# A change to a kernel

A Trainium2 kernel in Tile. Each change is traced through the code before it is run; then its result is given, and at the end why.

## The inputs

From the reference program:

~~~python
D_MODEL = 1024
BATCH = 1
SEQ = 1024
DEPTH = 1
DEC_BATCH = 8
DEC_SEQ = 8
PAST_LEN = 4096
PAGE_SIZE = 128
HEAD_DIM = 64
CONV_WIDTH = 3
A_WIDTH = D_MODEL // 4
B_HEADS = (3 * D_MODEL // 8) // HEAD_DIM
C_Q_HEADS = (3 * D_MODEL // 8) // HEAD_DIM
C_KV_HEADS = C_Q_HEADS // 3
B_WIDTH = B_HEADS * HEAD_DIM
C_WIDTH = C_Q_HEADS * HEAD_DIM
C_KV_WIDTH = C_KV_HEADS * HEAD_DIM
MIX_WIDTH = A_WIDTH + B_WIDTH + C_WIDTH
IN_WIDTH = 3 * A_WIDTH + 3 * B_WIDTH + C_WIDTH + 2 * C_KV_WIDTH
DILATIONS = ((128, 1), (512, 4), (2048, 16))
B_WINDOW_MAX = 2048
C_WINDOW = 128
BLOCK = 128
D_FF = -(-8 * D_MODEL // (3 * 256)) * 256
EPS = 1e-6
ATTN_SCALE = HEAD_DIM ** -0.5
kernel_name = "hybrid_conv_dilated_swa_decoder_step"
_drawn_inputs = setup_inputs
def setup_inputs(seed: int = 0) -> dict:
    key = jax.random.key(seed)
    ks = iter(jax.random.split(key, 32))
    nrm = lambda shape, scale=1.0: jax.random.normal(next(ks), shape, jnp.float32) * scale
    wb = min(B_WINDOW_MAX, PAST_LEN)
    wc = min(C_WINDOW, PAST_LEN)
    return {
        "x_prompt": nrm((BATCH, SEQ, D_MODEL)),
        "x_sample": nrm((DEC_BATCH, DEC_SEQ, D_MODEL)),
        "state_conv": nrm((DEPTH, DEC_BATCH, CONV_WIDTH - 1, A_WIDTH)),
        "cache_b_k": nrm((DEPTH, DEC_BATCH, wb, B_HEADS, HEAD_DIM)),
        "cache_b_v": nrm((DEPTH, DEC_BATCH, wb, B_HEADS, HEAD_DIM)),
        "cache_c_k": nrm((DEPTH, DEC_BATCH, wc, C_KV_HEADS, HEAD_DIM)),
        "cache_c_v": nrm((DEPTH, DEC_BATCH, wc, C_KV_HEADS, HEAD_DIM)),
        "c_prompt": nrm((BATCH, D_MODEL)),
        "c_sample": nrm((DEC_BATCH, D_MODEL)),
        "w_mod": nrm((DEPTH, D_MODEL, 6 * D_MODEL), 0.5 * D_MODEL ** -0.5),
        "b_mod": nrm((DEPTH, 6 * D_MODEL), 0.02),
        "norm_mix": 1.0 + nrm((DEPTH, D_MODEL), 0.02),
        "norm_ffn": 1.0 + nrm((DEPTH, D_MODEL), 0.02),
        "w_in": nrm((DEPTH, D_MODEL, IN_WIDTH), D_MODEL ** -0.5),
        "conv_w": nrm((DEPTH, CONV_WIDTH, A_WIDTH), CONV_WIDTH ** -0.5),
        "sinks": nrm((DEPTH, C_Q_HEADS)),
        "w_out": nrm((DEPTH, MIX_WIDTH, D_MODEL), MIX_WIDTH ** -0.5),
        "w_gate_up": nrm((DEPTH, D_MODEL, 2 * D_FF), D_MODEL ** -0.5),
        "w_down": nrm((DEPTH, D_FF, D_MODEL), D_FF ** -0.5),
        "norm_final": 1.0 + nrm((D_MODEL,), 0.02),
    }
def setup_inputs(seed=0):
    import zlib
    import numpy as np
    out = dict(_drawn_inputs(seed))
    spreads = {}
    factors = {'norm_ffn': 8.0, 'sinks': 8.0, 'norm_final': 2.833}
    for name, (base, spread) in spreads.items():
        noise = np.random.default_rng([zlib.crc32(name.encode()), seed]).standard_normal(out[name].shape)
        drawn = base * np.exp(spread * noise) if base else spread * noise
        out[name] = __import__('jax').numpy.asarray(drawn.astype(out[name].dtype))
    for name, factor in factors.items():
        out[name] = (out[name] * factor).astype(out[name].dtype)
    return out
~~~

## The kernel

This version passes the check below. Parts that the changes do not touch are left out, as marked.

~~~python
from contextlib import ExitStack
import numpy as np
import concourse.bass as bass
import concourse.tile as tile
from concourse import mybir
F32 = mybir.dt.float32
F32R = mybir.dt.float32r
AF = mybir.ActivationFunctionType
OP = mybir.AluOpType
PSUM = bass.MemoryType.PSUM
D = 1024
KC = 8
SEQ = 1024
NS = 64
T = SEQ + NS
DB = 8
DS = 8
WB = 2048
MRAW = 16
ORDER0 = "x0 m0 w0 x1 x2 m1 x3 x4 m2 w1 x5 x6 m3 x7 w2 m4 m5 m6 m7".split()
EARLY = 3
SHB = "toto"
SQ_AFTER = ((0,), (1,), (2,), (3,), (4,), (5,), (6,), (7,))
RSTD_AFTER = 7
RSTD_P = 0
RAWB = 5
SPB = 4
HRAW = 7
SMB = 2
PTB = 1
MODN = (1, 1, 2, 0, 1, 1, 0, 1, 1, 2, 2, 2)
MOD2 = 0
NPRE = 2
UB = 1
NEARLY = 1
SILU = True
FADD = ("gggggggg", "gggggggg", "vvvvvvvv")
FPOOL = ((1, 3, 5, 7), (1, 3, 5, 7), (2, 5, 7))
NADD = tuple("gggggggg")
NSUB = tuple("gggggggg")
NPRI = 0
MERGE = (0,) * 16
# ... lines 43 to 45 left out
DFF = 2816
NFF = DFF // 128
EPS = 1e-6
BIG = 1.0e30
GRP = ((0, 366), (366, 366), (732, 356))
NB = 10
CONV_C = ((), (), ())
CONV_B = ((), (), (0, 1))
FF_GROUPS = ((0, 4), (20, 2), (4, 4), (8, 4), (12, 4), (16, 4))
def build(nc, tc, d):
    st = tc.tile_pool
    with st(name="const", bufs=1) as cst, st(name="rows", bufs=1) as rows, \
            st(name="act", bufs=1) as actp, st(name="stream", bufs=1) as stream, \
            st(name="psum", bufs=1, space=PSUM) as psum:
        _build(nc, tc, d, cst, rows, actp, stream, psum)
def _build(nc, tc, d, cst, rows, actp, stream, psum):
    V, S, G, PE, SP = nc.vector, nc.scalar, nc.gpsimd, nc.tensor, nc.sync
    state = {"n": 0, "copies": [], "sub": SUB1, "nb": 0}
    start = ExitStack()
    stp = start.enter_context(tc.tile_pool(name="start", bufs=1))
    def ps_tile(tag):
        bufs = {"g": 3, "s": 2, "t": 2, "o": 1}[tag]
        return psum.tile([128, 512], F32, tag=tag, bufs=bufs, name="ps_" + tag)
    def row(name):
        return rows.tile([128, T], F32, tag="row", bufs=10, name=name)
    def act_tile():
        return actp.tile([128, 2, KC, 366], F32R, tag="act", bufs=3, name="act")
    def halves(raw, cols, pool, tag, bufs, sub, sp=None):
        if sp is None:
            sp = pool.tile([128, 2, 512], F32R, tag=tag, bufs=bufs, name=tag)
        S.activation(sp[:, 0, :cols], raw[:, :cols], AF.Copy)
        sub.tensor_tensor(sp[:, 1, :cols], raw[:, :cols], sp[:, 0, :cols].bitcast(F32), op=OP.subtract)
        return sp
    def load(src, cols=512, pool=None, tag="wraw", bufs=RAWB):
        raw = (pool or stream).tile([128, 512], F32, tag=tag, bufs=bufs, name=tag)
        SP.dma_start(raw[:, :cols], src)
        return raw
    def split(src, sp=None):
        state["n"] += 1
        return halves(load(src), 512, stream, "wsp", SPB, G if state["n"] % state["sub"] == 0 else V, sp)
    def next_copy(after):
        if state["copies"]:
            with tc.issue_after(after.ins):
                dst, src = state["copies"].pop(0)
                S.dma_start(dst, src)
# ... lines 91 to 102 left out
    cT = stp.tile([128, KC, 9], F32, name="cT")
    S.dma_start(cT, d["cT"])
    sel = cst.tile([128, 9], F32, name="sel")
    S.dma_start(sel, d["sel"])
    ident = cst.tile([128, 128], F32, name="ident")
# ... lines 108 to 110 left out
    def mod_load(t, pool, bufs, tag="mraw"):
        mraw[t] = [load(d["wmod"][t, q], 512, pool, tag, bufs) for q in range(4)]
    biasT = cst.tile([128, 48], F32, name="biasT")
    G.dma_start(biasT, d["bT"])
    gT = cst.tile([128, 24], F32, name="gT")
    G.dma_start(gT, d["gT"])
    convw = cst.tile([128, 2, 3], F32, name="convw")
    G.dma_start(convw, d["convw"])
    sinkB = cst.tile([128, 6], F32, name="sinkB")
    G.dma_start(sinkB, d["sinkB"])
    sinkS = cst.tile([128, 3], F32, name="sinkS")
    G.dma_start(sinkS, d["sinkS"])
    ones = cst.tile([128, 1], F32, name="ones")
# ... lines 124 to 128 left out
    MOD = cst.tile([128, 48, 9], F32, name="MOD")
    csil = cst.tile([128, KC, 32], F32, name="csil")
    V.memset(csil, 0.0)
    S.activation(csil[:, :, 0:9], cT, AF.Silu)
    smp = {}
    for n in ("kc", "vc", "qc0", "qc1", "qc2", "k0", "q0", "v0", "k1", "q1", "v1", "k2", "q2", "v2"):
        smp[n] = cst.tile([128, NS], F32, name="smp_" + n)
    mixS = cst.tile([128, 8, NS], F32, name="mixS")
    mixs = [mixS[:, i, :] for i in range(8)]
    def bc(ap):
        return ap.to_broadcast([128, DB, DS])
    def bi(ap):
        return ap.rearrange("p (b i) -> p b i", b=DB)
    def modb(blk):
        return MOD[:, blk, 1:9][:, :, None].to_broadcast([128, DB, DS])
    MOD_TILES = [(8 + 2 * k, 9 + 2 * k) for k in range(4)] + [(2 * k, 1 + 2 * k) for k in range(4)] + \
                [(16 + 2 * k, 17 + 2 * k) for k in range(4)] + \
                [(24 + k, 32 + k) for k in range(8)] + [(40 + 2 * k, 41 + 2 * k) for k in range(4)]
    def mod_tile(t, bank="g"):
        ps = ps_tile(bank)
        raws = mraw.pop(t)
        first = None
        for k in range(2):
            for q in (3, 2, 1, 0):
                with tc.issue_after(first.ins) if first is not None else ExitStack():
                    ins = PE.matmul(ps[32 * q:32 * q + 32, :256], lhsT=csil[:, 2 * q + k, :],
                                    rhs=raws[q][:, k * 256:k * 256 + 256], start=(k == 0), stop=(k == 1))
                first = first or ins
        mod_out(t, ps, 128, ps)
    def mod_out(t, ps, m, ps2):
        ev = cst.tile([128, 256], F32, tag="modev", bufs=1, name="modev")
# ... lines 160 to 163 left out
        for j, blk in enumerate(MOD_TILES[t]):
# ... lines 165 to 169 left out
            else:
                V.tensor_scalar(MOD[:, blk, :], ps2[:, 256 + j * 16:265 + j * 16], biasT[:, blk:blk + 1], None,
                                op0=OP.add)
    def mm3(ps, sp, kcs, a, n, koff=0, first=True, last=True, acol=None):
        m = len(kcs)
        for j, (wk, ak) in enumerate(kcs):
            w_hi, w_lo = sp(0, wk), sp(1, wk)
            PE.matmul(ps[:, :n], lhsT=w_hi, rhs=a(0, ak), start=first and j == 0, stop=False)
            PE.matmul(ps[:, :n], lhsT=w_hi, rhs=a(1, ak), start=False, stop=False)
            PE.matmul(ps[:, :n], lhsT=w_lo, rhs=a(0, ak), start=False, stop=last and j == m - 1)
    def wsel(sp):
        w = sp.rearrange("p h (k c) -> p h k c", c=128)
        return lambda h, k: w[:, h, k, :]
    def asel(acts, g):
        n = GRP[g][1] + (state["nb"] if acts is h and g == 2 else 0)
        return n, lambda h, k: acts[g][:, h, k, :n]
    def gemm(src, acts, gs, evac):
        pss = {g: ps_tile("g") for g in gs}
        for hf in range(2):
            w = src(hf) if callable(src) else split(src[hf])
            for g in gs:
                n, a = asel(acts, g)
                mm3(pss[g], wsel(w), [(k, hf * 4 + k) for k in range(4)], a, n, first=(hf == 0), last=(hf == 1))
                if hf:
                    ins = evac(pss[g], g)
        return ins
    def inv_rms(pool, sums, n):
        v = pool.tile([128, n], F32, tag="ir_v", bufs=2, name="ir_v")
        y = pool.tile([128, n], F32, tag="ir_y", bufs=2, name="ir_y")
        t = pool.tile([128, n], F32, tag="ir_t", bufs=2, name="ir_t")
        V.tensor_scalar(v, sums, 1.0 / D, EPS, op0=OP.mult, op1=OP.add)
        S.activation(y, v, AF.Sqrt)
        V.reciprocal(y, y)
        V.tensor_mul(t, y, y)
        V.tensor_mul(t, t, v)
        V.tensor_scalar(t, t, -0.5, 1.5, op0=OP.mult, op1=OP.add)
        V.tensor_mul(y, y, t)
        return y
    h = [act_tile() for _ in range(3)]
    wraw = {}
    def early_split(b, i):
        state["n"] += 1
        raw = wraw[b, i] = load(d["w_in"][b, i], 512, stp, "eraw", 2 * EARLY)
        return halves(raw, 512, stream, "wsp", SPB, G if state["n"] % state["sub"] == 0 else V)
# ... lines 214 to 223 left out
    acc = stp.tile([128, 1152], F32, name="acc0")
    G.memset(acc[:, T:], 1.0)
    gps = [[ps_tile("g") for _ in range(3)], [ps_tile("s"), ps_tile("s"), ps_tile("t")]]
    def square(k):
        if k == 0:
            S.activation(acc[:, :T], xr[0], AF.Square)
        else:
            sq = row("sq")
            S.activation(sq, xr[k], AF.Square)
            V.tensor_add(acc[:, :T], acc[:, :T], sq)
    def first_rstd():
# ... lines 235 to 237 left out
        rr = inv_rms(stp, pss[:, :9], 9)
        rrow = row("rrow")
        for g in range(3):
            ps = ps_tile("o")
# ... lines 242 to 248 left out
    for k in range(KC):
# ... lines 250 to 252 left out
        ts = stp.tile([128, NS], F32, tag="tsx", bufs=2, name="tsx")
        V.tensor_tensor(bi(ts), bi(r[:, SEQ:]), modb(8 + k), op=OP.mult)
        for g, (c0, n) in enumerate(GRP):
# ... lines 256 to 271 left out
    def bias_tile():
        return cst.tile([128, 9], F32, tag="bias", bufs=4, name="bias")
    def evac_norm(ps, g, r, s, b, scale=None):
        c0, n = GRP[g]
        m = min(n, SEQ - c0)
        if g == 2:
            if state["nb"]:
                S.activation(b, ps[:, n:n + 9], AF.Copy, scale=scale or 1.0)
            if scale:
                V.scalar_tensor_tensor(s, ps[:, m:n], scale, rrow[:, SEQ:], op0=OP.mult, op1=OP.mult)
            else:
                V.tensor_tensor(s, ps[:, m:n], rrow[:, SEQ:], op=OP.mult)
        return V.tensor_tensor(r[:, c0:c0 + m], ps[:, :m], rrow[:, c0:c0 + m], op=OP.mult)
    def bias_s(b):
        return b[:, 1:9][:, :, None].to_broadcast([128, DB, DS])
    def evac_plain(ps, g, r, s, b, scale=None):
        c0, n = GRP[g]
        m = min(n, SEQ - c0)
        evac_norm(ps, g, r, s, b, scale)
        return add_bias(g, r, s, b, scale)
    def add_bias(g, r, s, b, scale):
        c0, n = GRP[g]
        m = min(n, SEQ - c0)
        ins = S.activation(r[:, c0:c0 + m], r[:, c0:c0 + m], AF.Identity, bias=b[:, 0:1], scale=scale or 1.0)
        if g == 2:
            V.tensor_tensor(bi(s), bi(s), bias_s(b), op=OP.add)
        return ins
    def proj(blk, evac):
        return gemm(d["w_in"][blk], h, (2, 0, 1), evac)
# ... lines 301 to 303 left out
    def late_mod(n):
        for _ in range(min(n, len(mods))):
            t = mods.pop(0)
            mod_load(t, stream, RAWB, "wraw")
            mod_tile(t)
    def proj_plain(blk, name):
        r = prow[name] = row("p_" + name)
        b = bias_tile()
        scale = -0.125 if name[0] == "q" else None
        next_copy(proj(blk, lambda ps, g: evac_plain(ps, g, r, smp[name], b, scale)))
        late_mod(MODN[prow_n[0]])
        prow_n[0] += 1
    early = [("kc", None), ("vc", None), ("qc0", -0.125), ("qc1", -0.125)][:EARLY]
    for i, (name, scale) in enumerate(early):
        r = prow[name] = row("p_" + name)
        if i < 2:
            for g in range(3):
                evac_norm(gps[i][g], g, r, smp[name], None, scale)
        else:
            gemm(lambda hf: early_split(i, hf), h, range(3),
                 lambda ps, g: evac_norm(ps, g, r, smp[name], None, scale))
    shT = stp.tile([128, KC, 32], F32, name="shT")
# ... lines 326 to 331 left out
    c0 = GRP[2][1]
# ... lines 333 to 336 left out
    for i, (name, scale) in enumerate(early):
        ps = ps_tile(SHB[i % 4])
        first = None
        for hf in range(2):
# ... lines 341 to 345 left out
        ev = stp.tile([128, 128], F32, tag="bev", bufs=2, name="bev")
# ... lines 347 to 353 left out
    mix = [None] * 8
    def conv_steps(a):
        u, cv = row("u"), row("cv")
        mix[a] = cv
        ext = cst.tile([128, DB, 10], F32, tag="ext", bufs=1, name="ext")
# ... lines 359 to 362 left out
        def times(ps, g, t, b, y, ys):
            c0, n = GRP[g]
            m = min(n, SEQ - c0)
            evac_norm(ps, g, t, t[:, SEQ:], b)
            ins = V.scalar_tensor_tensor(y[:, c0:c0 + m], t[:, c0:c0 + m], b[:, 0:1], y[:, c0:c0 + m],
                                         op0=OP.add, op1=OP.mult)
            if g == 2:
                V.tensor_tensor(bi(t[:, SEQ:]), bi(t[:, SEQ:]), bias_s(b), op=OP.add)
                V.tensor_tensor(ys, y[:, SEQ:], t[:, SEQ:], op=OP.mult)
            return ins
# ... lines 373 to 376 left out
        V.tensor_scalar(cv[:, :SEQ], u[:, :SEQ], w[2], None, op0=OP.mult)
        V.scalar_tensor_tensor(cv[:, 1:SEQ], u[:, 0:SEQ - 1], w[1], cv[:, 1:SEQ], op0=OP.mult, op1=OP.add)
        V.scalar_tensor_tensor(cv[:, 2:SEQ], u[:, 0:SEQ - 2], w[0], cv[:, 2:SEQ], op0=OP.mult, op1=OP.add)
        cs = bi(cv[:, SEQ:])
        V.tensor_scalar(cs, ext[:, :, 2:10], w[2], None, op0=OP.mult)
# ... lines 382 to 388 left out
    def conv(*a):
        for i in a:
            for _ in convs[i]:
                pass
    with tc.tile_pool(name="attn", bufs=1) as at:
        maskB = at.tile([128, SEQ], F32, name="maskB")
        SP.dma_start(maskB, d["maskB"])
        maskC = at.tile([128, 256], F32, name="maskC")
        SP.dma_start(maskC, d["maskC"])
        def kv_stacks(kn, vn):
            kr, vr = prow[kn], prow[vn]
            KH = []
            KL = at.tile([128, SEQ], F32R, tag="KL", bufs=1, name="KL")
            for hd in range(2):
                kh = at.tile([128, SEQ], F32R, tag="KH", bufs=2, name="KH")
                o = 64 * hd
                S.activation(kh[o:o + 64, :], kr[o:o + 64, :SEQ], AF.Copy)
                G.dma_start(kh[64 - o:128 - o, :], kh[o:o + 64, :])
                G.tensor_tensor(KL[o:o + 64, :], kr[o:o + 64, :SEQ], kh[o:o + 64, :].bitcast(F32),
                                op=OP.subtract)
                KH.append(kh)
            Vt = at.tile([128, 8, 2, 2, 64], F32R, tag="V", bufs=1, name="Vt")
            for q in range(2):
                ps = ps_tile("t")
                for k in range(4):
                    PE.transpose(ps[:, k * 128:(k + 1) * 128], vr[:, (q * 4 + k) * 128:(q * 4 + k + 1) * 128],
                                 ident)
                pv = ps.rearrange("p (k h d) -> p k h d", k=4, h=2)
                S.activation(Vt[:, q * 4:q * 4 + 4, :, 0, :], pv, AF.Copy)
                V.tensor_tensor(Vt[:, q * 4:q * 4 + 4, :, 1, :], pv,
                                Vt[:, q * 4:q * 4 + 4, :, 0, :].bitcast(F32), op=OP.subtract)
            return KH, KL, Vt
        def attend(qn, stacks, mixrow, sinks=None):
# ... lines 422 to 424 left out
            for hd in range(2):
                o = 64 * hd
                for j in range(4):
                    QS = at.tile([128, 256], F32R, tag="QS", bufs=3, name="QS")
                    qsrc = qr[o:o + 64, 256 * j:256 * j + 256]
                    S.activation(QS[o:o + 64, :], qsrc, AF.Copy)
                    G.tensor_tensor(QS[64 - o:128 - o, :], qsrc, QS[o:o + 64, :].bitcast(F32),
                                    op=OP.subtract)
                    P = []
                    for qi in range(2):
                        i = 2 * j + qi
                        k0 = max(0, i - 1) if windowed else 0
                        nk = (i + 1 - k0) * 128
                        Sb = at.tile([128, 1024], F32, tag="S", bufs=3, name="Sb")
                        st = at.tile([128, 8], F32, tag="st", bufs=4, name="st")
                        if nk <= 512:
                            segs = [(0, nk)]
                        else:
                            a = (nk // 256 + 1) // 2 * 256 if nk % 512 else 512
# ... lines 444 to 466 left out
                        S.activation(Sb[:, :ne], Sb[:, :ne], AF.Exp, scale=-1.0, bias=m,
                                     accum_out=st[:, 3:4])
                        V.reciprocal(st[:, 4:5], st[:, 3:4])
                        V.tensor_scalar(Sb[:, :nk], Sb[:, :nk], st[:, 4:5], None, op0=OP.mult)
                        P.append((Sb, k0))
                    po = ps_tile("o")
                    if windowed:
                        todo = [(2 * j, (0, 1)), (2 * j + 1, (1,))]
# ... lines 475 to 481 left out
                    for ch in chunks:
# ... lines 483 to 490 left out
                        PT = at.tile([128, 2, 512], F32R, tag="PT", bufs=3, name="PT")
                        S.activation(PT[:, 0, :col], pt[:, :col], AF.Copy)
                        V.tensor_tensor(PT[:, 1, :col], pt[:, :col], PT[:, 0, :col].bitcast(F32), op=OP.subtract)
                        for kb, c0, qis in lay:
# ... lines 495 to 501 left out
                    tmp = at.tile([64, 256], F32, tag="fold", bufs=2, name="fold")
# ... lines 503 to 506 left out
        SP.dma_start(d["kc_n"], smp["kc"])
        SP.dma_start(d["vc_n"], smp["vc"])
        stacks = kv_stacks("kc", "vc")
        for j in range(3):
            if 2 + j >= EARLY:
                proj_plain(2 + j, f"qc{j}")
            mix[5 + j] = prow[f"qc{j}"]
            attend(f"qc{j}", stacks, mix[5 + j], [sinkB[:, j:j + 1], sinkB[:, 3 + j:4 + j]])
# ... lines 515 to 526 left out
    mx, x1 = {}, {}
    def split_mix(g, dst):
        c0, n = GRP[g]
        m = min(n, SEQ - c0)
        for k in range(KC):
            S.activation(dst[:, 0, k, :m], mix[k][:, c0:c0 + m], AF.Copy)
            V.tensor_tensor(dst[:, 1, k, :m], mix[k][:, c0:c0 + m], dst[:, 0, k, :m].bitcast(F32), op=OP.subtract)
            if m < n:
                S.activation(dst[:, 0, k, m:n], mixs[k], AF.Copy)
                V.tensor_tensor(dst[:, 1, k, m:n], mixs[k], dst[:, 0, k, m:n].bitcast(F32), op=OP.subtract)
    state["sub"] = SUB2
    samp = ExitStack()
    sm = samp.enter_context(tc.tile_pool(name="samp", bufs=1))
    maskS = sm.tile([128, 1424], F32, name="maskS")
    SP.dma_start(maskS, d["maskS"])
    bm = sm.tile([128, DB], F32, name="bm")
    SP.dma_start(bm, d["bm"])
    QZ = [sm.tile([128, DB, 32], F32, name=f"QZ{i}") for i in range(2)]
    for q in QZ:
        G.memset(q, 0.0)
    px = sm.tile([128, 128], F32, name="px")
    G.memset(px, 0.0)
    vn = sm.tile([128, 4, 128], F32, name="vn")
    G.memset(vn, 0.0)
    ps = ps_tile("t")
# ... lines 552 to 554 left out
    def spread_q(name):
        state["q"] = state.get("q", 0) + 1
        Q = QZ[state["q"] % 2]
        for hd in range(2):
            o = 64 * hd
            for par in range(2):
                G.tensor_copy(Q[o:o + 64, par::2, par * 16 + hd * 8:par * 16 + hd * 8 + 8],
                              bi(smp[name])[o:o + 64, par::2])
        return Q
    def stream_in(src, w, par, new=None):
        raw = sm.tile([128, 4, 264], F32, tag="raw", bufs=HRAW, name="raw")
        SP.dma_start(raw[:, :, :w], src)
        if new is not None:
            G.tensor_copy(raw[:, :, w:w + 8], bi(smp[new])[:, par::2])
        return raw
    def scores(ps, n, Q, keys):
        for par in range(2):
            for j in range(4):
                PE.matmul(ps[32 * j:32 * j + 32, :n], lhsT=Q[:, 2 * j + par, :], rhs=keys[par][:, j, :n],
                          start=(par == 0), stop=(par == 1))
    def mins(ps, n, dst, mask, init, out):
        V.tensor_tensor_reduce(dst, ps[:, :n], mask, scale=1.0, scalar=init, op0=OP.add, op1=OP.min, accum_out=out)
    def probs(Sb, nk, st, m, sink=None):
# ... lines 578 to 586 left out
        PT = sm.tile([128, 11, 128], F32, tag="PTs", bufs=PTB, name="PTs")
# ... lines 588 to 595 left out
    def weigh(PT, st, values, nt, new, idx):
# ... lines 597 to 603 left out
        ob = sm.tile([128, 256], F32, tag="ob", bufs=1, name="ob")
# ... lines 605 to 613 left out
    def new_st():
        return sm.tile([128, 8], F32, tag="stb", bufs=2, name="stb")
    def scores_tile():
        return sm.tile([128, 1296], F32, tag="SM", bufs=SMB, name="SM")
    def sample_steps():
        kc = [stream_in(d["cck"][:, par::2], 128, par, "kc") for par in range(2)]
        vc = [stream_in(d["ccv"][:, par::2], 128, par) for par in range(2)]
        for j in range(3):
# ... lines 622 to 625 left out
            PT = probs(Sb, 128, st, st[:, 2:3], sinkS[:, j:j + 1])
            weigh(PT, st, lambda par, k: vc[par][:, :, :128], 1, 0, 5 + j)
            yield
        for p in range(3):
# ... lines 630 to 640 left out
            PT = probs(Sb, 1280, st, st[:, 2:3])
            yield
            held = {}
            def values(par, k):
                if (par, k // 2) not in held:
                    src = d["bv0"][p][:, :, k:k + 2] if k < 8 else d["bv1"][p][:, :, k - 2:k]
                    held[par, k // 2] = stream_in(src[par::2].rearrange("b p k f -> p b (k f)"), 256, par)
                return held[par, k // 2][:, :, (k % 2) * 128:(k % 2) * 128 + 128]
            weigh(PT, st, values, 10, 1 + p, 2 + p)
            yield
    def w_out(m, gs):
        c0, c1 = GRP[gs[0]][0], GRP[gs[-1]][0] + GRP[gs[-1]][1]
        x1[m] = mix[m]
        SP.dma_start(x1[m][:, c0:c1], d["xT"][m][:, c0:c1])
        gemm(d["w_out"][m], mx, gs, lambda ps, g: add_gated(m, g, ps, 16))
    tsp = cst
    def add_gated(m, g, ps, gate):
        c0, n = GRP[g]
        k = min(n, SEQ - c0)
        ins = V.scalar_tensor_tensor(x1[m][:, c0:c0 + k], ps[:, :k], MOD[:, gate + m, 0:1],
                                     x1[m][:, c0:c0 + k], op0=OP.mult, op1=OP.add)
        if g == 2:
            t = tsp.tile([128, NS], F32, tag="ts", bufs=2, name="ts")
            V.tensor_tensor(bi(t), bi(ps[:, k:n]), modb(gate + m), op=OP.mult)
            ins = V.tensor_tensor(x1[m][:, SEQ:], x1[m][:, SEQ:], t, op=OP.add)
        return ins
    scratch = {}
    def eng(c):
        return G if c == "g" else V
    def tmp():
        if "ff" in scratch:
            return scratch["ff"].tile([128, 366], F32, tag="tmp", bufs=4, name="tmp")
        scratch["i"] = i = (scratch.get("i", 0) + 1) % 13
        return scratch["free"][:, 768 + 366 * i:768 + 366 * (i + 1)]
    def acc_tile(g):
        if "ff" in scratch:
            return scratch["ff"].tile([128, 384], F32, tag="acc", bufs=2, name="acc")
        return scratch["free"][:, 384 * g:384 * g + 384]
    def rstd(g, adds):
        c0, n = GRP[g]
        acc = acc_tile(g)
        G.memset(acc[:, n:], 1.0)
        S.activation(acc[:, :n], x1[0][:, c0:c0 + n], AF.Square)
        for k in range(1, KC):
            sq = tmp()
            S.activation(sq[:, :n], x1[k][:, c0:c0 + n], AF.Square)
            eng(adds[k]).tensor_add(acc[:, :n], acc[:, :n], sq[:, :n])
        ps = ps_tile("t" if "ff" in scratch else "g")
        for t in range(3):
            PE.matmul(ps[:, t:t + 1], lhsT=acc[:, t * 128:(t + 1) * 128], rhs=ones, start=True, stop=True)
        y = inv_rms(cst, ps[:, :3], 3)
        r = ps_tile("s" if "ff" in scratch else "g")
        for t in range(3):
            PE.matmul(r[:, t * 128:(t + 1) * 128], lhsT=y[:, t:t + 1].to_broadcast([128, 128]), rhs=ident,
                      start=True, stop=True)
        return r
    h2 = [None] * 3
    def second_norm(g):
        c0, n = GRP[g]
        m = min(n, SEQ - c0)
        r = rstd(g, NADD)
        h2[g] = act_tile()
        for k in range(KC):
            t = tmp()
            hi, lo = h2[g][:, 0, k, :n], h2[g][:, 1, k, :n]
            shift = MOD[:, 24 + k, 0:1]
            V.scalar_tensor_tensor(t[:, :m], x1[k][:, c0:c0 + m], MOD[:, 32 + k, 0:1], r[:, :m],
                                   op0=OP.mult, op1=OP.mult)
            S.activation(hi[:, :m], t[:, :m], AF.Identity, bias=shift)
            V.scalar_tensor_tensor(lo[:, :m], t[:, :m], shift, hi[:, :m].bitcast(F32), op0=OP.add, op1=OP.subtract)
            if g == 2:
                V.tensor_tensor(t[:, m:n], x1[k][:, c0 + m:c0 + n], r[:, m:n], op=OP.mult)
                V.tensor_tensor(bi(t[:, m:n]), bi(t[:, m:n]), modb(32 + k), op=OP.mult)
                V.tensor_tensor(bi(t[:, m:n]), bi(t[:, m:n]), modb(24 + k), op=OP.add)
                S.activation(hi[:, m:n], t[:, m:n], AF.Copy)
                G.tensor_tensor(lo[:, m:n], t[:, m:n], hi[:, m:n].bitcast(F32), op=OP.subtract)
    def gate_up(f, u, hh, gs, silu=True):
        def ev_gate(ps, g):
            c0, n = GRP[g]
            if silu:
                return S.activation(u[:, c0:c0 + n], ps[:, :n], AF.Silu)
            S.activation(u[:, c0:c0 + n], ps[:, :n], AF.Tanh, scale=0.5)
            return V.scalar_tensor_tensor(u[:, c0:c0 + n], u[:, c0:c0 + n], 1.0, ps[:, :n], op0=OP.add, op1=OP.mult)
        def ev_up(ps, g):
            c0, n = GRP[g]
            if silu:
                ins = V.tensor_tensor(u[:, c0:c0 + n], u[:, c0:c0 + n], ps[:, :n], op=OP.mult)
            else:
                ins = V.scalar_tensor_tensor(u[:, c0:c0 + n], u[:, c0:c0 + n], 0.5, ps[:, :n], op0=OP.mult, op1=OP.mult)
            if hh is not None:
                split_hid(u, hh, c0, n)
            return ins
        ins = gemm(d["w_gu"][f, 0], h2, gs, ev_gate)
        if f not in copied:
            copied.add(f)
            next_copy(ins)
            next_copy(ins) if f < 8 else None
        gemm(d["w_gu"][f, 1], h2, gs, ev_up)
    copied = set()
    def split_hid(u, hh, c0, n):
        S.activation(hh[:, 0, c0:c0 + n], u[:, c0:c0 + n], AF.Copy)
        V.tensor_tensor(hh[:, 1, c0:c0 + n], u[:, c0:c0 + n], hh[:, 0, c0:c0 + n].bitcast(F32), op=OP.subtract)
    def down(w, m, g, hid):
        c0, n = GRP[g]
        ps = ps_tile("g")
        mm3(ps, w, [(k, k) for k in range(len(hid))], lambda hl, k: hid[k][:, hl, c0:c0 + n], n)
        add_gated(m, g, ps, 40)
    def down_steps(f0, hid, gs):
        if len(hid) == 4:
            for m in range(KC):
                w = wsel(split(d["w_dn"][f0 // 4, m]))
                for g in gs:
                    down(w, m, g, hid)
                yield
            return
        for q in range(4):
            w = wsel(split(d["w_dl"][q]))
            for m in range(2 * q, 2 * q + 2):
                for g in gs:
                    down(lambda hl, k: w(hl, m % 2 * 2 + k), m, g, hid)
            yield
    def down_all(f0, hid, gs):
        for _ in down_steps(f0, hid, gs):
            pass
    def ahead_steps():
# ... lines 766 to 771 left out
        scratch["free"] = actp.tile([128, 2 * KC * 366], F32, tag="act", bufs=3, name="free")
# ... lines 773 to 775 left out
        with tc.high_priority(offset=NPRI):
            second_norm(0)
        yield
        with tc.high_priority(offset=NPRI):
            second_norm(1)
        yield
        flat = act_tile().rearrange("p h k c -> p (h k c)")
        hid = [flat[:, f * 1464:f * 1464 + 1464].rearrange("p (h c) -> p h c", h=2)
               for f in range(4)]
        for f0, nf in FF_GROUPS[:NEARLY]:
# ... lines 786 to 798 left out
    FE = FF_GROUPS[NEARLY][0]
    with tc.tile_pool(name="mid", bufs=1) as mid:
        scratch["ff"] = mid
        state["sub"] = SUB3
        mx[2] = mid.tile([128, 2, KC, 366], F32R, name="mx2")
        split_mix(2, mx[2])
        for m in range(KC):
            w_out(m, (2,))
        second_norm(2)
        first = [row("u_ff") for _ in range(NPRE)]
        for f, u in enumerate(first):
            gate_up(FE + f, u, None, (0, 1))
    with tc.tile_pool(name="ffn", bufs=1) as ff:
        scratch["ff"] = ff
        def hid_tile():
            return ff.tile([128, 2, T], F32R, tag="hid", bufs=5, name="hid")
        def u_tile():
            return ff.tile([128, T], F32, tag="u", bufs=UB, name="u")
        for f0, nf in FF_GROUPS[:NEARLY]:
            hid = []
            for f in range(nf):
                hh = hid_tile()
                gate_up(f0 + f, u_tile(), hh, (2,))
                hid.append(hh)
            down_all(f0, hid, (2,))
        for f0, nf in FF_GROUPS[NEARLY:]:
            hid = []
            for f in range(f0, f0 + nf):
# ... lines 827 to 830 left out
                else:
                    u, hh = u_tile(), hid_tile()
                    gate_up(f, u, hh, range(3))
                hid.append(hh)
            if (f0, nf) != FF_GROUPS[-1]:
                down_all(f0, hid, range(3))
        flat = act_tile().rearrange("p h k c -> p (h k c)")
        ws = []
        for m in range(KC):
            sp = None if m < SPB else flat[:, (m - SPB) * 1024:(m - SPB) * 1024 + 1024].rearrange(
                "p (h c) -> p h c", h=2)
            ws.append(wsel(split(d["w_dn"][f0 // 4, m], sp=sp)))
        for g, (c0, n) in enumerate(GRP):
            for m in range(KC):
                down(ws[m], m, g, hid)
            r = rstd(g, FADD[g])
            if FPOOL[g]:
                rs = ff.tile([128, 366], F32, tag="rs", bufs=1, name="rs")
                S.activation(rs[:, :n], r[:, :n], AF.Copy)
            for k in range(KC):
                y, gain = x1[k][:, c0:c0 + n], gT[:, 16 + k:17 + k]
# ... lines 852 to 858 left out
def _w_blocks(w, cols):
    return np.stack([w[:, c].reshape(2, 4, 128, 128).transpose(0, 2, 1, 3).reshape(2, 128, 512) for c in cols])
def _c_head_cols(base):
    return [np.concatenate([base + 64 * j + np.arange(64), base + 64 * (3 + j) + np.arange(64)]) for j in range(3)]
# ... lines 863 to 890 left out
def _chunks(v, n):
    return v.reshape(n, 128).T
def _mod_blocks():
    return [(8 + 2 * k, 9 + 2 * k) for k in range(4)] + [(2 * k, 1 + 2 * k) for k in range(4)] + \
        [(16 + 2 * k, 17 + 2 * k) for k in range(4)] + \
        [(24 + k, 32 + k) for k in range(8)] + [(40 + 2 * k, 41 + 2 * k) for k in range(4)]
def kernel(**inputs):
# ... lines 898 to 901 left out
    w_in = a["w_in"][0]
# ... lines 903 to 909 left out
    w_out = a["w_out"][0][perm]
# ... lines 911 to 915 left out
    cv = a["cache_b_v"][0].reshape(8, 128, 2, 8, 3, 128).transpose(2, 4, 0, 1, 3, 5)
# ... lines 917 to 929 left out
        w_in=_w_blocks(w_in, cols),
        w_out=_w_blocks(w_out, [128 * m + ar for m in range(8)]),
# ... lines 932 to 946 left out
    for k, v in arrays.items():
        d[k] = nc.dram_tensor("in_" + k, v.shape, mybir.dt.from_np(v.dtype), kind="ExternalInput").ap()
    for k, s in outs.items():
        d[k] = nc.dram_tensor("out_" + k, s, F32, kind="ExternalOutput").ap()
# ... lines 951 to 958 left out
    def prompt(t, hds):
        return t.reshape(hds * 64, -1).T.reshape(1, 1, -1, hds, 64)
    def new(t, hds):
        return t.reshape(hds * 64, 8, 8).transpose(1, 2, 0).reshape(8, 8, hds * 64)
    def window(av, bvv, n):
        bvv = np.concatenate([bvv, n[:, None]], axis=1)
        return np.stack([av, bvv], axis=2).reshape(1, 8, 2048, 6, 64)
# ... lines 966 to 973 left out
    return tuple(np.ascontiguousarray(t) for t in res)
~~~

## The check

Each version is built for the chip and then run in the instruction-level simulator with its race detector on. The run must end, and the outputs must be finite and agree with the reference within bounds. A version can fail by a data race, a semaphore race, a deadlock, NaN or inf, wrong values, a read of memory that it has not written, or a refusal by the build. The simulator fills memory that was never written with NaN and refuses most reads of bytes that still belong to an earlier tile. Tile gives a tile its slot at its first write; tiles of one tag take their slots in the order in which the code first writes them, while other ready work may be reordered; a deadlock over slots is found when the kernel is built.

## Change 1, to the kernel above

~~~diff
--- before.py
+++ after.py
@@ -17,12 +17,26 @@
 DS = 8
 WB = 2048
 MRAW = 16
-ORDER0 = "x0 m0 w0 x1 x2 m1 x3 x4 m2 w1 x5 x6 m3 x7 w2 m4 m5 m6 m7".split()
-EARLY = 3
+ORDER0 = "x0 m0 w0 x1 x2 m1 x3 x4 m2 w1 x5 x6 m3 x7 w2 m4 m5 m6 m7".replace("w2 ", "").split()
+EARLY = 2
+ROWS = 10
+TMB = 3
+CVE = tuple("v")[0]
+MIXE = tuple("gggggggg")
+SBB = 3
+PTP = 3
+QSB = 3
+STB = 4
+NORM = tuple("vvvvvvvv")
+NORMW = tuple("vv")
+MRB = 4
+WPRI = 0
+Q0_FIRST = True
+RB = "oto"
 SHB = "toto"
 SQ_AFTER = ((0,), (1,), (2,), (3,), (4,), (5,), (6,), (7,))
 RSTD_AFTER = 7
-RSTD_P = 0
+RSTD_P = 500
 RAWB = 5
 SPB = 4
 HRAW = 7
@@ -30,8 +44,7 @@
 PTB = 1
 MODN = (1, 1, 2, 0, 1, 1, 0, 1, 1, 2, 2, 2)
 MOD2 = 0
-NPRE = 2
-UB = 1
+NPRE = 3
 NEARLY = 1
 SILU = True
 FADD = ("gggggggg", "gggggggg", "vvvvvvvv")
@@ -51,6 +64,7 @@
 NB = 10
 CONV_C = ((), (), ())
 CONV_B = ((), (), (0, 1))
+LAST = ((0, 416), (416, 416), (832, 256))
 FF_GROUPS = ((0, 4), (20, 2), (4, 4), (8, 4), (12, 4), (16, 4))
 def build(nc, tc, d):
     st = tc.tile_pool
@@ -63,11 +77,13 @@
     state = {"n": 0, "copies": [], "sub": SUB1, "nb": 0}
     start = ExitStack()
     stp = start.enter_context(tc.tile_pool(name="start", bufs=1))
+    def eng(c):
+        return G if c == "g" else V
     def ps_tile(tag):
         bufs = {"g": 3, "s": 2, "t": 2, "o": 1}[tag]
         return psum.tile([128, 512], F32, tag=tag, bufs=bufs, name="ps_" + tag)
     def row(name):
-        return rows.tile([128, T], F32, tag="row", bufs=10, name=name)
+        return rows.tile([128, T], F32, tag="row", bufs=ROWS, name=name)
     def act_tile():
         return actp.tile([128, 2, KC, 366], F32R, tag="act", bufs=3, name="act")
     def halves(raw, cols, pool, tag, bufs, sub, sp=None):
@@ -82,7 +98,9 @@
         return raw
     def split(src, sp=None):
         state["n"] += 1
-        return halves(load(src), 512, stream, "wsp", SPB, G if state["n"] % state["sub"] == 0 else V, sp)
+        raw = load(src)
+        with tc.high_priority(offset=WPRI):
+            return halves(raw, 512, stream, "wsp", SPB, G if state["n"] % state["sub"] == 0 else V, sp)
     def next_copy(after):
         if state["copies"]:
             with tc.issue_after(after.ins):
@@ -238,7 +256,7 @@
         rr = inv_rms(stp, pss[:, :9], 9)
         rrow = row("rrow")
         for g in range(3):
-            ps = ps_tile("o")
+            ps = ps_tile(RB[g])
             for t in range(3):
                 PE.matmul(ps[:, t * 128:(t + 1) * 128],
                           lhsT=rr[:, 3 * g + t:3 * g + t + 1].to_broadcast([128, 128]), rhs=ident,
@@ -296,8 +314,8 @@
         if g == 2:
             V.tensor_tensor(bi(s), bi(s), bias_s(b), op=OP.add)
         return ins
-    def proj(blk, evac):
-        return gemm(d["w_in"][blk], h, (2, 0, 1), evac)
+    def proj(blk, evac, gs=(2, 0, 1)):
+        return gemm(d["w_in"][blk], h, gs, evac)
     prow = {}
     prow_n = [0]
     mods = list(range(8, 24))
@@ -310,18 +328,20 @@
         r = prow[name] = row("p_" + name)
         b = bias_tile()
         scale = -0.125 if name[0] == "q" else None
+        if blk == 2:
+            proj(blk, lambda ps, g: evac_norm(ps, g, r, smp[name], b, scale), range(3))
+            for g in range(3):
+                ins = add_bias(g, r, smp[name], b, scale)
+            next_copy(ins)
+            return
         next_copy(proj(blk, lambda ps, g: evac_plain(ps, g, r, smp[name], b, scale)))
         late_mod(MODN[prow_n[0]])
         prow_n[0] += 1
-    early = [("kc", None), ("vc", None), ("qc0", -0.125), ("qc1", -0.125)][:EARLY]
+    early = [("kc", None), ("vc", None)]
     for i, (name, scale) in enumerate(early):
         r = prow[name] = row("p_" + name)
-        if i < 2:
-            for g in range(3):
-                evac_norm(gps[i][g], g, r, smp[name], None, scale)
-        else:
-            gemm(lambda hf: early_split(i, hf), h, range(3),
-                 lambda ps, g: evac_norm(ps, g, r, smp[name], None, scale))
+        for g in range(3):
+            evac_norm(gps[i][g], g, r, smp[name], None, scale)
     shT = stp.tile([128, KC, 32], F32, name="shT")
     G.memset(shT, 0.0)
     for t in range(4, 8):
@@ -374,7 +394,10 @@
         yield
         V.tensor_copy(ext[:, :, 2:10], bi(u[:, SEQ:]))
         w = [convw[:, a, i:i + 1] for i in range(3)]
-        V.tensor_scalar(cv[:, :SEQ], u[:, :SEQ], w[2], None, op0=OP.mult)
+        if CVE == "s":
+            S.activation(cv[:, :SEQ], u[:, :SEQ], AF.Copy, scale=w[2])
+        else:
+            eng(CVE).tensor_scalar(cv[:, :SEQ], u[:, :SEQ], w[2], None, op0=OP.mult)
         V.scalar_tensor_tensor(cv[:, 1:SEQ], u[:, 0:SEQ - 1], w[1], cv[:, 1:SEQ], op0=OP.mult, op1=OP.add)
         V.scalar_tensor_tensor(cv[:, 2:SEQ], u[:, 0:SEQ - 2], w[0], cv[:, 2:SEQ], op0=OP.mult, op1=OP.add)
         cs = bi(cv[:, SEQ:])
@@ -425,7 +448,7 @@
             for hd in range(2):
                 o = 64 * hd
                 for j in range(4):
-                    QS = at.tile([128, 256], F32R, tag="QS", bufs=3, name="QS")
+                    QS = at.tile([128, 256], F32R, tag="QS", bufs=QSB, name="QS")
                     qsrc = qr[o:o + 64, 256 * j:256 * j + 256]
                     S.activation(QS[o:o + 64, :], qsrc, AF.Copy)
                     G.tensor_tensor(QS[64 - o:128 - o, :], qsrc, QS[o:o + 64, :].bitcast(F32),
@@ -435,8 +458,8 @@
                         i = 2 * j + qi
                         k0 = max(0, i - 1) if windowed else 0
                         nk = (i + 1 - k0) * 128
-                        Sb = at.tile([128, 1024], F32, tag="S", bufs=3, name="Sb")
-                        st = at.tile([128, 8], F32, tag="st", bufs=4, name="st")
+                        Sb = at.tile([128, 1024], F32, tag="S", bufs=SBB, name="Sb")
+                        st = at.tile([128, 8], F32, tag="st", bufs=STB, name="st")
                         if nk <= 512:
                             segs = [(0, nk)]
                         else:
@@ -467,7 +490,11 @@
                         S.activation(Sb[:, :ne], Sb[:, :ne], AF.Exp, scale=-1.0, bias=m,
                                      accum_out=st[:, 3:4])
                         V.reciprocal(st[:, 4:5], st[:, 3:4])
-                        V.tensor_scalar(Sb[:, :nk], Sb[:, :nk], st[:, 4:5], None, op0=OP.mult)
+                        e = NORM[i] if not windowed else NORMW[qi]
+                        if e == "s":
+                            S.activation(Sb[:, :nk], Sb[:, :nk], AF.Copy, scale=st[:, 4:5])
+                        else:
+                            eng(e).tensor_scalar(Sb[:, :nk], Sb[:, :nk], st[:, 4:5], None, op0=OP.mult)
                         P.append((Sb, k0))
                     po = ps_tile("o")
                     if windowed:
@@ -488,7 +515,7 @@
                                 Sb, k0 = P[qi]
                                 PE.transpose(pt[:, col:col + 128], Sb[:, (kb - k0) * 128:(kb - k0 + 1) * 128], ident)
                                 col += 128
-                        PT = at.tile([128, 2, 512], F32R, tag="PT", bufs=3, name="PT")
+                        PT = at.tile([128, 2, 512], F32R, tag="PT", bufs=PTP, name="PT")
                         S.activation(PT[:, 0, :col], pt[:, :col], AF.Copy)
                         V.tensor_tensor(PT[:, 1, :col], pt[:, :col], PT[:, 0, :col].bitcast(F32), op=OP.subtract)
                         for kb, c0, qis in lay:
@@ -506,9 +533,11 @@
         SP.dma_start(d["cv_p"], prow["vc"][:, SEQ - 128:SEQ])
         SP.dma_start(d["kc_n"], smp["kc"])
         SP.dma_start(d["vc_n"], smp["vc"])
+        if Q0_FIRST:
+            proj_plain(2, "qc0")
         stacks = kv_stacks("kc", "vc")
         for j in range(3):
-            if 2 + j >= EARLY:
+            if j or not Q0_FIRST:
                 proj_plain(2 + j, f"qc{j}")
             mix[5 + j] = prow[f"qc{j}"]
             attend(f"qc{j}", stacks, mix[5 + j], [sinkB[:, j:j + 1], sinkB[:, 3 + j:4 + j]])
@@ -530,7 +559,8 @@
         m = min(n, SEQ - c0)
         for k in range(KC):
             S.activation(dst[:, 0, k, :m], mix[k][:, c0:c0 + m], AF.Copy)
-            V.tensor_tensor(dst[:, 1, k, :m], mix[k][:, c0:c0 + m], dst[:, 0, k, :m].bitcast(F32), op=OP.subtract)
+            eng(MIXE[k]).tensor_tensor(dst[:, 1, k, :m], mix[k][:, c0:c0 + m], dst[:, 0, k, :m].bitcast(F32),
+                                       op=OP.subtract)
             if m < n:
                 S.activation(dst[:, 0, k, m:n], mixs[k], AF.Copy)
                 V.tensor_tensor(dst[:, 1, k, m:n], mixs[k], dst[:, 0, k, m:n].bitcast(F32), op=OP.subtract)
@@ -652,53 +682,53 @@
         c0, c1 = GRP[gs[0]][0], GRP[gs[-1]][0] + GRP[gs[-1]][1]
         x1[m] = mix[m]
         SP.dma_start(x1[m][:, c0:c1], d["xT"][m][:, c0:c1])
-        gemm(d["w_out"][m], mx, gs, lambda ps, g: add_gated(m, g, ps, 16))
+        gemm(d["w_out"][m], mx, gs, lambda ps, g: add_gated(m, GRP[g], ps, 16))
     tsp = cst
-    def add_gated(m, g, ps, gate):
-        c0, n = GRP[g]
+    def add_gated(m, rng, ps, gate):
+        c0, n = rng
         k = min(n, SEQ - c0)
         ins = V.scalar_tensor_tensor(x1[m][:, c0:c0 + k], ps[:, :k], MOD[:, gate + m, 0:1],
                                      x1[m][:, c0:c0 + k], op0=OP.mult, op1=OP.add)
-        if g == 2:
+        if k < n:
             t = tsp.tile([128, NS], F32, tag="ts", bufs=2, name="ts")
             V.tensor_tensor(bi(t), bi(ps[:, k:n]), modb(gate + m), op=OP.mult)
             ins = V.tensor_tensor(x1[m][:, SEQ:], x1[m][:, SEQ:], t, op=OP.add)
         return ins
     scratch = {}
-    def eng(c):
-        return G if c == "g" else V
     def tmp():
         if "ff" in scratch:
-            return scratch["ff"].tile([128, 366], F32, tag="tmp", bufs=4, name="tmp")
+            return scratch["ff"].tile([128, 416], F32, tag="tmp", bufs=TMB, name="tmp")
         scratch["i"] = i = (scratch.get("i", 0) + 1) % 13
         return scratch["free"][:, 768 + 366 * i:768 + 366 * (i + 1)]
     def acc_tile(g):
         if "ff" in scratch:
             return scratch["ff"].tile([128, 384], F32, tag="acc", bufs=2, name="acc")
         return scratch["free"][:, 384 * g:384 * g + 384]
-    def rstd(g, adds):
-        c0, n = GRP[g]
-        acc = acc_tile(g)
-        G.memset(acc[:, n:], 1.0)
+    def rstd(rng, adds, acc):
+        c0, n = rng
+        nt = (n + 127) // 128
+        if n < nt * 128:
+            G.memset(acc[:, n:nt * 128], 1.0)
         S.activation(acc[:, :n], x1[0][:, c0:c0 + n], AF.Square)
         for k in range(1, KC):
             sq = tmp()
             S.activation(sq[:, :n], x1[k][:, c0:c0 + n], AF.Square)
             eng(adds[k]).tensor_add(acc[:, :n], acc[:, :n], sq[:, :n])
         ps = ps_tile("t" if "ff" in scratch else "g")
-        for t in range(3):
+        for t in range(nt):
             PE.matmul(ps[:, t:t + 1], lhsT=acc[:, t * 128:(t + 1) * 128], rhs=ones, start=True, stop=True)
-        y = inv_rms(cst, ps[:, :3], 3)
+        y = inv_rms(cst, ps[:, :nt], nt)
         r = ps_tile("s" if "ff" in scratch else "g")
-        for t in range(3):
+        for t in range(nt):
             PE.matmul(r[:, t * 128:(t + 1) * 128], lhsT=y[:, t:t + 1].to_broadcast([128, 128]), rhs=ident,
                       start=True, stop=True)
         return r
     h2 = [None] * 3
-    def second_norm(g):
+    def second_rstd(g):
+        return rstd(GRP[g], NADD, acc_tile(g))
+    def second_norm(g, r):
         c0, n = GRP[g]
         m = min(n, SEQ - c0)
-        r = rstd(g, NADD)
         h2[g] = act_tile()
         for k in range(KC):
             t = tmp()
@@ -740,24 +770,24 @@
     def split_hid(u, hh, c0, n):
         S.activation(hh[:, 0, c0:c0 + n], u[:, c0:c0 + n], AF.Copy)
         V.tensor_tensor(hh[:, 1, c0:c0 + n], u[:, c0:c0 + n], hh[:, 0, c0:c0 + n].bitcast(F32), op=OP.subtract)
-    def down(w, m, g, hid):
-        c0, n = GRP[g]
+    def down(w, m, rng, hid):
+        c0, n = rng
         ps = ps_tile("g")
         mm3(ps, w, [(k, k) for k in range(len(hid))], lambda hl, k: hid[k][:, hl, c0:c0 + n], n)
-        add_gated(m, g, ps, 40)
+        add_gated(m, rng, ps, 40)
     def down_steps(f0, hid, gs):
         if len(hid) == 4:
             for m in range(KC):
                 w = wsel(split(d["w_dn"][f0 // 4, m]))
                 for g in gs:
-                    down(w, m, g, hid)
+                    down(w, m, GRP[g], hid)
                 yield
             return
         for q in range(4):
             w = wsel(split(d["w_dl"][q]))
             for m in range(2 * q, 2 * q + 2):
                 for g in gs:
-                    down(lambda hl, k: w(hl, m % 2 * 2 + k), m, g, hid)
+                    down(lambda hl, k: w(hl, m % 2 * 2 + k), m, GRP[g], hid)
             yield
     def down_all(f0, hid, gs):
         for _ in down_steps(f0, hid, gs):
@@ -773,11 +803,10 @@
         for m in range(KC):
             w_out(m, (0, 1))
             yield
-        with tc.high_priority(offset=NPRI):
-            second_norm(0)
+        r = [second_rstd(g) for g in range(2)]
         yield
-        with tc.high_priority(offset=NPRI):
-            second_norm(1)
+        for g in range(2):
+            second_norm(g, r[g])
         yield
         flat = act_tile().rearrange("p h k c -> p (h k c)")
         hid = [flat[:, f * 1464:f * 1464 + 1464].rearrange("p (h c) -> p h c", h=2)
@@ -804,7 +833,7 @@
         split_mix(2, mx[2])
         for m in range(KC):
             w_out(m, (2,))
-        second_norm(2)
+        second_norm(2, second_rstd(2))
         first = [row("u_ff") for _ in range(NPRE)]
         for f, u in enumerate(first):
             gate_up(FE + f, u, None, (0, 1))
@@ -812,13 +841,11 @@
         scratch["ff"] = ff
         def hid_tile():
             return ff.tile([128, 2, T], F32R, tag="hid", bufs=5, name="hid")
-        def u_tile():
-            return ff.tile([128, T], F32, tag="u", bufs=UB, name="u")
         for f0, nf in FF_GROUPS[:NEARLY]:
             hid = []
             for f in range(nf):
                 hh = hid_tile()
-                gate_up(f0 + f, u_tile(), hh, (2,))
+                gate_up(f0 + f, row("u"), hh, (2,))
                 hid.append(hh)
             down_all(f0, hid, (2,))
         for f0, nf in FF_GROUPS[NEARLY:]:
@@ -829,7 +856,7 @@
                     split_hid(u, hh, 0, GRP[2][0])
                     gate_up(f, u, hh, (2,))
                 else:
-                    u, hh = u_tile(), hid_tile()
+                    u, hh = row("u"), hid_tile()
                     gate_up(f, u, hh, range(3))
                 hid.append(hh)
             if (f0, nf) != FF_GROUPS[-1]:
@@ -840,12 +867,12 @@
             sp = None if m < SPB else flat[:, (m - SPB) * 1024:(m - SPB) * 1024 + 1024].rearrange(
                 "p (h c) -> p h c", h=2)
             ws.append(wsel(split(d["w_dn"][f0 // 4, m], sp=sp)))
-        for g, (c0, n) in enumerate(GRP):
+        for g, (c0, n) in enumerate(LAST):
             for m in range(KC):
-                down(ws[m], m, g, hid)
-            r = rstd(g, FADD[g])
+                down(ws[m], m, (c0, n), hid)
+            r = rstd((c0, n), FADD[g], ff.tile([128, 512], F32, tag="lacc", bufs=1, name="lacc"))
             if FPOOL[g]:
-                rs = ff.tile([128, 366], F32, tag="rs", bufs=1, name="rs")
+                rs = ff.tile([128, 416], F32, tag="rs", bufs=1, name="rs")
                 S.activation(rs[:, :n], r[:, :n], AF.Copy)
             for k in range(KC):
                 y, gain = x1[k][:, c0:c0 + n], gT[:, 16 + k:17 + k]
~~~

### Trace

**Step 1. Hunks in order.**
- Constants: "w2" leaves `ORDER0`; `EARLY` 3 to 2; `ROWS = 10`; `TMB`, `QSB`, `STB`, `SBB`, `PTP` set; `RSTD_P` 0 to 500; `NPRE` 2 to 3; `UB` removed; `LAST` added.
- `row` uses `bufs=ROWS`; `eng` moves up.
- `split`: halves inside `high_priority(offset=0)`.
- `first_rstd`: broadcast banks "o", "t", "o".
- `proj` takes `gs`; `proj_plain` gets a path for block 2; `early` holds only kc and vc.
- Conv multiply, normalisation and mix subtraction choose an engine.
- `proj_plain(2, "qc0")` is now called ahead of `kv_stacks`.
- `add_gated`, `rstd` and `down` take ranges; `second_rstd` is separated.
- `u_tile` (pool ff) is replaced by `row("u")`.
- The last group runs over `LAST`, with new `lacc` and wider `rs` and `tmp`.

**Step 2. Early split.** Does anything still want w2? `early` has two names, and both take `evac_norm(gps[i][g], ...)`. `early_split` is no longer called by that loop. The eraw pool has `2 * EARLY` = 4 buffers for w0 and w1, two halves each. The loop that consumes `ORDER0` is left out. Nothing printed needs a third block.

**Step 3. qc0 projection.** For block 2, `proj(..., range(3))` calls `evac_norm` for groups 0, 1, 2. At g=2 it writes b from `ps[:, n:n + 9]` if `state["nb"]` is set. Only afterwards does `add_bias` run for the three groups, so b is written before its first read. `r[:, SEQ:]` is not written here, and the sample part goes to `smp["qc0"]`. `scale` is -0.125 for both product and bias, as in the plain path. `mix[5] = prow["qc0"]` still finds its name, because `if j or not Q0_FIRST` skips only j=0, already done. Values agree. The return before `late_mod` leaves `prow_n` unchanged; formerly qc0 was early and did not advance it either.

**Step 4. Banks in first_rstd.** `gps` holds three "g", two "s" and one "t". "t" has two buffers, so `RB[1]` = "t" can use the other. The tag of `pss` and the readers' lines are left out. The printed part shows one free "t".

**Step 5. Engine choices.** `CVE` is "v", `NORM` and `NORMW` are "v": the same Vector operations. `MIXE` is "g": `mix[k]` and `dst` are both in SBUF, so GpSimd meets no PSUM operand. The PSUM ban stated by the Trainium skill's "PSUM — Partial Sum Buffer" is kept.

**Step 6. Ranges of LAST.** 416 + 416 + 256 = 1088 = T. For (0,416), nt = 4; memset covers 416:512, the activation 0:416, and `lacc` has 512 columns. r writes 4·128 = 512 fp32, one bank. For (832,256), k = min(256, 192) = 192, and 64 sample columns remain, equal to NS; nt = 2 and 256 < 256 is false, so no memset is needed. `tmp` and `rs` are 416 wide. `FADD` and `FPOOL` have three entries. Per-partition space in ff loses u's 4352 bytes, 864 in tmp and 3072 in acc, and gains 2048 in lacc and 200 in rs. Shapes and space hold.

**Step 7. Two rstd results at once.** `r = [second_rstd(g) for g in range(2)]` holds two "g" banks across one yield. Peak inside the second call is r0 with ps, then r0 with r1, two of three. `acc_tile` uses `scratch["free"]` columns 0:384 and 384:768, disjoint; tmp starts at 768. What is interleaved at the yield is partly left out. No cycle follows from the printed lines.

**Step 8. Row slots in mid.** Which rows are live when `first` is written? `x1[m] = mix[m]` for eight m: conv rows cv (`mix[a]`), the three qc rows, and the three B rows (their assignment is left out, but `x1[m][:, SEQ:]` needs full rows). Each is written by `w_out` and read by every later `down` through `add_gated`, and finally as `y`. So eight slots stay held to the end. The passing code had 8 + NPRE 2 = 10, exactly the bufs.

Now `first = [row("u_ff") for _ in range(NPRE)]` with NPRE = 3:
- f=0: `gate_up(20, u0, None, (0, 1))`; `S.activation(u[:, c0:c0 + n], ...)` takes slot nine.
- f=1: u1 takes slot ten.
- f=2: u2's first write needs an eleventh.

**Step 9. Can u0 be released first?** Its `split_hid` and group-2 `gate_up` for f=20 come in the second ffn loop. They are tied to `hid` tiles, and `hid` is first written in code order. Four earlier hid tiles belong to `FF_GROUPS[:1]` = (0,4). Their first write is `split_hid(u, hh, ...)` on `row("u")`. Those rows are of tag "row" and are first written after u2. The cycle is: u2 waits for u0's slot; u0's readers need hid tile five; hid tiles one to four need row("u"); row("u") comes after u2 in tag order. Other ready work may move, but none of it frees a slot.

**Step 10. Is NPRE the only cause?** With u0 and u1 alone, ten slots would be full, and `gate_up(f0 + f, row("u"), hh, (2,))` would then ask for an eleventh before FE's group releases anything. The old `u_tile` came from pool ff, outside tag "row", and its removal puts this second demand on the same ten slots. The cycle therefore stands on two independent counts.

**Step 11. Index of the third pre-pass.** FE = `FF_GROUPS[1][0]` = 20 and f runs to 2, so `d["w_gu"][22, 0]` is asked for, while NFF = 22 gives blocks 0..21. The line that builds w_gu is left out, and how the builder treats such an index is not stated. If it rejects the index while tracing, that would come before slot scheduling.

**Step 12. Weighing.** The slot cycle is certain on every schedule: eight x1 rows plus two u_ff rows fill ROWS = 10, and the next first write of tag "row" can never be given a slot. Slot deadlocks are found when the kernel is built. The out-of-range block 22 is a second fault whose handling is unseen and could turn the report into a refusal or a bounds error. Hunks 2 to 7 close. The forecast is a deadlock over "row" slots.

Verdict before the run: it deadlocks (chance of passing: 3 in 100).

### Result

The version was refused by the build.

~~~text
IndexError: index 22 for dimension 0 is out of range [0, 22) for [22, 2, 2, 128, 512]. Note bass does not support negative indexing.
  line 979, in kernel: build(nc, tc, d)
  line 74, in build: _build(nc, tc, d, cst, rows, actp, stream, psum)
  line 839, in _build: gate_up(FE + f, u, None, (0, 1))
  line 763, in gate_up: ins = gemm(d["w_gu"][f, 0], h2, gs, ev_gate)
~~~

## Trying a fix

Step 11 found it: `FE` 20 plus f = 2 is the message's index 22, outside [0, 22), set off by `NPRE = 3`. Two would fit the weights but leave step 10's row cycle. One pre-pass mends both, keeping `row("u")` and adding no space.

~~~diff
--- before.py
+++ after.py
@@ -45,5 +45,5 @@
 MODN = (1, 1, 2, 0, 1, 1, 0, 1, 1, 2, 2, 2)
 MOD2 = 0
-NPRE = 3
+NPRE = 1
 NEARLY = 1
 SILU = True
~~~

Only block 20 is pre-computed, so the index stays within 22 blocks. Eight `x1` rows and one `u_ff` row leave the tenth slot, which each `row("u")` takes and frees after its `split_hid`; block 21 takes the same slot. The left-out branch that chooses between `first` and `row("u")` likely follows `NPRE`; if it follows the group instead, block 21 fails. Faults hidden behind the tracing error, in space or slots, remain the other risk. Chance of passing: 77 in 100.

The patched version passed the check.

The run confirms that one pre-pass builds and passes; step 10's row cycle with two was never run, nor was the patched version on a chip. The patch cures the fault, giving up block 21's pre-pass, which the kernel before the change had. "block 21 takes the same slot" need not hold: block 20's `u_ff` slot may be free by then. The branch on `NPRE` was a guess. Restoring `u_tile` with two pre-passes is another possible fix, and it was not run.

## Why change 1 failed

The deciding rule is the builder's range check, stated by the message: an index must lie inside its dimension, and the check acts while the Python code is still running, before Tile schedules slots on leaving its context. Before the change, `NPRE = 2` matched the two blocks of the group `(20, 2)`, the last of the weights, so the loop ended on the last valid block.

On a chip. The build refuses this version, so no program exists and nothing reaches a chip.

The trace in hindsight. Step 11 reached the cause but left the builder's handling open, and step 12 wrongly forecast a slot deadlock as the outcome. Step 11 itself had noted that a rejection while tracing comes before slot scheduling. The printed `DFF // 128`, `FF_GROUPS` and the plain Python indexing showed an access with no valid block behind it, whatever the report would be called. That fault needed no schedule to arise, so it belonged ahead of a cycle that only the later scheduler could find.

Steps 8 to 10 count eight `x1` rows plus the pre-pass rows against `ROWS = 10`, and one more for `row("u")`. The arithmetic recounts, but that deadlock was not run, and "certain on every schedule" in step 12 was stronger than any run shows. The patched version does not have that shortage: eight rows, one `u_ff` row and one `row("u")` make 10, equal to `ROWS = 10`. Its pass agrees with the count without proving the deadlock.

To carry over. When a change alters a loop count such as `NPRE`, the base index it is added to, or the array's extent, compute the last index against that extent, and rank an out-of-range index met while tracing ahead of any slot deadlock found in scheduling.
